# A change to a kernel

A Trainium2 kernel in raw Bass for eight cores. Each change is traced through the code before it is run; then its result is given, and at the end why.

## The inputs

From the reference program:

~~~python
D_MODEL = 1024
BATCH = 1
SEQ = 2048
DEPTH = 2
GRID_W = 64
CTX_LEN = 256
N_EVEN = (DEPTH + 1) // 2
N_ODD = DEPTH // 2
EPS = 1e-6
ROPE_BASE = 10000.0
RET_HEADS = 4
RET_DK = 128
RET_DV = 128
RET_QK_W = RET_HEADS * RET_DK
RET_W = RET_HEADS * RET_DV
RET_CHUNK = 128
POOL_GROUPS = 4
POOL_GC = 128
POOL_W = POOL_GROUPS * POOL_GC
POOL_WINDOWS = (2, 4, 8, 16)
EVEN_IN = 2 * RET_QK_W + 2 * RET_W + 2 * POOL_W
EVEN_OUT = RET_W + POOL_W
DIFF_HEADS = 8
DIFF_DH = 64
DIFF_DV = 2 * DIFF_DH
DIFF_QK_W = DIFF_HEADS * 2 * DIFF_DH
DIFF_W = DIFF_HEADS * DIFF_DV
ODD_IN = 2 * DIFF_QK_W + 2 * DIFF_W
Q_BLOCK = 128
kernel_name = "hybrid_retention_pool_diffattn_prefix_dit"
_drawn_inputs = setup_inputs
def setup_inputs(seed: int = 0) -> dict:
    key = jax.random.key(seed)
    ks = jax.random.split(key, 18)
    f32 = jnp.float32
    d = D_MODEL
    base_decay = jnp.log(-jnp.log1p(-(2.0 ** (-5.0 - jnp.arange(RET_HEADS, dtype=f32)))))
    return {
        "x": jax.random.normal(ks[0], (BATCH, SEQ, d), f32),
        "c": jax.random.normal(ks[1], (BATCH, d), f32),
        "ctx": jax.random.normal(ks[2], (BATCH, CTX_LEN, d), f32),
        "c_ctx": jax.random.normal(ks[3], (d,), f32),
        "ada_w": jax.random.normal(ks[4], (DEPTH, d, 3 * d), f32) * (0.5 * d ** -0.5),
        "ada_b": jax.random.normal(ks[5], (DEPTH, 3 * d), f32) * 0.01,
        "norm_pre": 1.0 + 0.05 * jax.random.normal(ks[6], (DEPTH, d), f32),
        "norm_post": 1.0 + 0.05 * jax.random.normal(ks[7], (DEPTH, d), f32),
        "ev_w_in": jax.random.normal(ks[8], (N_EVEN, d, EVEN_IN), f32) * d ** -0.5,
        "ev_w_out": jax.random.normal(ks[9], (N_EVEN, EVEN_OUT, d), f32) * EVEN_OUT ** -0.5,
        "ret_decay_logit": base_decay[None, None, :] + 0.05 * jax.random.normal(ks[10], (N_EVEN, 2, RET_HEADS), f32),
        "pool_w": jax.random.normal(ks[11], (N_EVEN, POOL_GROUPS, POOL_GC, POOL_GC), f32) * POOL_GC ** -0.5,
        "pool_scale": 1.0 + 0.1 * jax.random.normal(ks[12], (N_EVEN, POOL_W), f32),
        "od_w_in": jax.random.normal(ks[13], (N_ODD, d, ODD_IN), f32) * d ** -0.5,
        "od_w_out": jax.random.normal(ks[14], (N_ODD, DIFF_W, d), f32) * DIFF_W ** -0.5,
        "diff_lambda": 0.1 * jax.random.normal(ks[15], (N_ODD, 4, DIFF_DH), f32),
        "diff_subln": 1.0 + 0.05 * jax.random.normal(ks[16], (N_ODD, DIFF_DV), f32),
    }
def setup_inputs(seed=0):
    import zlib
    import numpy as np
    out = dict(_drawn_inputs(seed))
    spreads = {}
    factors = {'ada_b': 2.869, 'norm_post': 2.847, 'pool_scale': 3.073, 'diff_subln': 3.677}
    for name, (base, spread) in spreads.items():
        noise = np.random.default_rng([zlib.crc32(name.encode()), seed]).standard_normal(out[name].shape)
        drawn = base * np.exp(spread * noise) if base else spread * noise
        out[name] = __import__('jax').numpy.asarray(drawn.astype(out[name].dtype))
    for name, factor in factors.items():
        out[name] = (out[name] * factor).astype(out[name].dtype)
    return out
~~~

## The kernel

This version passes the check below. Parts that the changes do not touch are left out, as marked.

~~~python
import math
from contextlib import ExitStack
import numpy as np
import concourse.bass as bass
from concourse import mybir
F32 = mybir.dt.float32
F32R = mybir.dt.float32r
ALU = mybir.AluOpType
ACT = mybir.ActivationFunctionType
AX = mybir.AxisListType.X
P = 128
D = 1024
KC = D // P
SEQ, CTX = 2048, 256
# ... lines 15 to 17 left out
OWN = SEQ // NCORES
QT = OWN // P
EPS = 1e-6
GRID_W = 64
ROPE_BASE = 10000.0
RH = 4
PG = 4
POOL_WINDOWS = (2, 4, 8, 16)
HALO = 16
EDGE = max(POOL_WINDOWS) // 2
DH = 64
AH = 8
LAM_INIT = 0.8 - 0.6 * math.exp(-0.3 * 1)
# ... lines 31 to 37 stand in the diff
    dict(name="qk0", tiles=(0, NT), src="norm", layer=0, post="rope", rope=0),
    dict(name="vg0", tiles=(0, NT), src="load", layer=0, post="gate"),
    dict(name="pg0", tiles=(0, NT), src="load", layer=0, post="gate"),
    dict(name="out0", tiles=(0, NT), src="load", layer=0, post="residual"),
    dict(name="k1", tiles=(0, NT), src="norm", layer=1, post="rope", rope=1),
    dict(name="v1", tiles=(0, NT), src="load", layer=1, post="copy"),
    dict(name="q1", tiles=(0, QT), src="load", layer=1, post="rope", rope=1, own=True),
# ... lines 45 to 54 left out
    return sum(q["tiles"][1] for q in PASSES[:p] if want(q))
def host_constants():
    rows = np.repeat(np.arange(SEQ // GRID_W), GRID_W).astype(np.float32)
    cols = np.tile(np.arange(GRID_W), SEQ // GRID_W).astype(np.float32)
# ... lines 59 to 75 left out
    dec_cols = np.stack([P - 1 - t, t], 1).astype(np.float32)
# ... lines 77 to 100 left out
def halo_of_groups(halo):
    edges = halo.reshape(2, HALO, 3, PG, P // EDGE, EDGE)[..., ::P // EDGE - 1, :]
    rows = np.zeros((2, HALO, PG, 3, PG, 2, EDGE), np.float32)
# ... lines 104 to 108 left out
def build(nc, A, out):
    def dram(name, shape):
        return nc.dram_tensor(name, shape, F32, kind="Internal").ap()
    hT = [dram("hT0", (NT, P, KC, P)), dram("hT1", (NT, P, KC, P))]
# ... lines 113 to 126 left out
    def weight_chunk(p, k):
        return w_in[p][0].rearrange("(k c) (m n) -> k c m n", c=P, n=D)[k, :, w_col[p], :]
    ctx = ExitStack()
    def sb(name, shape, dt=F32, at=ctx):
        return at.enter_context(nc.sbuf_tensor(name, shape, dt))
    def sem(name):
        return ctx.enter_context(nc.semaphore(name))
    with ctx:
        ident = sb("ident_s", [P, P])
        own_rows = sb("own_rows_s", [P, QT], mybir.dt.uint32)
        cond = sb("cond_s", [P, KC, 2])
        cond_silu = sb("cond_silu", [P, KC, 2])
        npre = sb("npre_s", [P, 2, KC])
        adab = sb("adab_s", [P, 2, 3 * KC])
        shift = sb("shift", [P, 2, KC, 2])
        scale = sb("scale", [P, 2, KC, 2])
# ... lines 143 to 147 left out
        lam_sum = sb("lam_sum", [P, 2])
        lam_exp = sb("lam_exp", [P, 2])
        neg_lam = sb("neg_lam", [P, 2])
        subln = sb("subln_s", [P, 2, P])
        minus_half = sb("minus_half", [P, RH])
        eps_col = sb("eps_col", [P, RH])
# ... lines 154 to 159 stand in the diff
        k_arg = sb("k_arg", [P, 2, RH])
        k_dec = sb("k_dec", [P, 2, RH])
        c_dec = sb("c_dec", [P, 2, RH])
        ss = sb("ss", [P, 2, 1])
        ms = sb("ms", [P, 2, 1])
        rstd = sb("rstd", [P, 2, 1])
        ss2 = sb("ss2", [P, 2, 1])
        ms2 = sb("ms2", [P, 2, 1])
        rstd2 = sb("rstd2", [P, 2, 1])
# ... lines 169 to 177 stand in the diff
        whi[1] = sb("whi1", [P, KC, D], F32R, set1)
# ... lines 179 to 184 stand in the diff
        x_sq = sb("x_sq", [P, D], at=mid)
        rope_in = sb("rope_in", [P, 2, 2 * P], at=mid)
        t_sin_start = nc.sbuf_bytes_remaining
        t_sin = sb("t_sin", [P, D], at=mid)
        yT_hi = sb("yT_hi", [P, KC, P], F32R, mid)
        yT_lo = sb("yT_lo", [P, KC, P], F32R, mid)
        idle_end = nc.sbuf_bytes_remaining
# ... lines 192 to 197 left out
        a_raw = sb("a_raw", [P, 2, KC, P], at=mid)
        a_hi, a_lo = [None, None], [None, None]
# ... lines 200 to 205 left out
        whi[0] = sb("whi0", [P, KC, D], F32R, set0)
        wlo[0] = sb("wlo0", [P, KC, D], F32R, set0)
# ... lines 208 to 284 left out
        w_att = sb("w_att", [P, 2, D], at=att)
        assert nc.sbuf_bytes_remaining >= mid_set0, "attention runs into weight set 0"
        att.close()
        ps = ctx.enter_context(nc.psum_tensor("ps", [P, 8, HB], F32))
        y_ps = [ps[:, 2 * j:2 * j + 2, :] for j in range(2)]
        tp_ps = [ps[:, 4 + 2 * j:6 + 2 * j, :] for j in range(2)]
# ... lines 291 to 298 stand in the diff
        s_mod = sem("s_mod")
        s_fin = sem("s_fin")
        s_diag = sem("s_diag")
        s_gate_ps = sem("s_gate_ps")
        s_gate = sem("s_gate")
        s_more = sem("s_more")
        s_set = sem("s_set")
        s_sete = sem("s_sete")
        s_stage = sem("s_stage")
        s_w_first = [sem(f"s_w_first{c}") for c in range(KC)]
# ... lines 309 to 311 left out
        s_w_hi = sem("s_w_hi")
# ... lines 313 to 322 left out
        s_xn = sem("s_xn")
        s_xT = sem("s_xT")
        s_mo = sem("s_mo")
        s_hi = sem("s_hi")
        s_split = sem("s_split")
        s_mm = sem("s_mm")
# ... lines 329 to 335 left out
        s_hst = [sem(f"s_hst{j}") for j in range(2)]
# ... lines 337 to 355 left out
            n = PASSES[p]["tiles"][1] // 2
# ... lines 357 to 359 left out
            return PASSES[p]["tiles"][1] == QT
# ... lines 361 to 377 left out
        def weights_done(p, c):
            on_dve = split_on_dve(p, c)
            so_far = [(r, i) for r in range(p + 1) for i in range(KC) if (r, i) <= (p, c) and split_on_dve(r, i) == on_dve]
            return (s_w_lo_dve if on_dve else s_w_lo_pool), len(so_far)
# ... lines 382 to 397 left out
            stage_over(e, k)
        def prepared(p):
            return p in (BACK + 1, NP_ - 1)
# ... lines 401 to 469 stand in the diff
                nonlocal n
                n += 1
                ins.then_inc(s_set, 1)
                e.wait_ge(s_set, n)
            e.sem_inc(s_split, 2)
            e.sem_inc(s_mm, 2)
            step(e.memset(minus_half[:, :], -0.5))
            step(e.memset(eps_col[:, :], EPS))
# ... lines 478 to 513 stand in the diff
            e.tensor_tensor(wlo[0][:, c, :], w_first[c], whi[0][:, c, :], ALU.subtract).then_inc(weights_done(0, c)[0], 1)
        c_rows = [x_n[:, :], x_sq[:, :]]
        mod_in = [t_cos[:, :], t_sin[:, :], x_in[:, 1, :]]
        mod_junk = x_in[:, 0, :]
# ... lines 518 to 524 left out
        def sp_conditionings(e):
            e.wait_ge(s_xn, base(MOD_PASS, is_norm))
            for st in range(2):
                e.dma_start(x_in[:, st, :], row_broadcast(A["cond_rows"][st])).then_inc(s_c_in, 16)
# ... lines 529 to 540 left out
        def act_mod(e):
            e.wait_ge(s_c_in, 32)
            e.wait_ge(s_xT, base(MOD_PASS, is_norm))
# ... lines 544 to 556 left out
            if L == PASSES[MOD_PASS]["tiles"][1] - 1:
                dve_mod_end(e)
        def dve_mod_end(e):
            n = 0
            def step(ins):
                nonlocal n
                n += 1
                ins.then_inc(s_fin, 1)
                e.wait_ge(s_fin, n)
            e.wait_ge(s_mod, MOD_COLUMNS)
            for part, dst in enumerate((shift, scale)):
                bias = adab[:, 1, part * KC:(part + 1) * KC].unsqueeze(2).to_broadcast([P, KC, 2])
# ... lines 569 to 579 left out
        def pe_gate(e, g):
# ... lines 581 to 583 left out
            for b in range(2):
                mm = e.matmul(gate_ps[g][:, b, :], ones[:, :], diag[g][:, b * HB:(b + 1) * HB], start=True, stop=True)
# ... lines 586 to 606 left out
        def ge(e, s, v):
            if v > 0:
                e.wait_ge(s, v)
# ... lines 610 to 634 left out
        def pe_back(e, m, j):
# ... lines 636 to 639 left out
            for h in range(RH):
                mm = e.matmul(back_U(j)[:, h, :], back_scaled(j)[:, h, :], x_in[:, j, HB + h * P:HB + (h + 1) * P],
                              start=True, stop=True)
            mm.then_inc(s_b_U, 1)
        def dve_back(e, m, j):
# ... lines 645 to 648 left out
            for h in range(RH):
                ins = e.scalar_tensor_tensor(out=back_state(1 - j)[:, h, :], in0=back_state(j)[:, h, :],
# ... lines 651 to 684 left out
        def sp_weights(e, p, i):
            e.wait_ge(*(weights_done(p, i - W_SLOTS) if i >= W_SLOTS else weights_done(p - 1, i + KC - W_SLOTS)))
            if p == 1 and i == 0:
                for c in (KC - 2, KC - 1):
                    e.wait_ge(*weights_done(0, c))
            e.dma_start(w_raw[:, w_slot(p, i), :], weight_chunk(p, i)).then_inc(s_w_in[w_slot(p, i)], 16)
        def sp_load(e, p, L, i, j, first):
            q = PASSES[p]
            t0 = q["tiles"][0]
            if is_norm(q):
                if not first:
                    e.wait_ge(s_xn, base(p, is_norm) + L - 1)
                if ahead(p):
                    e.wait_ge(s_y, base(p) + j - 1)
                    e.wait_ge(s_st[j], 8 * base(p, lambda r: not keeps_T(r)))
                src = A["x_all"] if q["layer"] == 0 else x1
                e.dma_start(x_in[:, j, :], src.rearrange("(t p) d -> t p d", p=P)[L + t0]).then_inc(s_x_in[j], 16)
                return
            e.wait_ge(s_split, base(p) + L + 1)
            if first and j == 0 and is_norm(PASSES[p - 1]):
                for s in s_hst:
                    e.wait_ge(s, 8 * base(p, is_norm))
            if is_resid(q):
                src = mixT[L]
            else:
                src = hT[q["layer"]][L + t0]
            e.dma_start(a_raw[:, j], src).then_inc(s_a_in[j], 16)
# ... lines 712 to 715 left out
        def sp_late(e, p, L, i, j, first):
            q = PASSES[p]
            t0 = q["tiles"][0]
# ... lines 719 to 724 left out
            if is_resid(q) and p != NP_ - 1:
                if not first:
                    e.wait_ge(s_y, base(p) + L - 1)
                else:
                    e.wait_ge(s_xn, base(p, is_norm))
                src = A["x_all"]
                e.dma_start(x_in[:, j, :], src.rearrange("(t p) d -> t p d", p=P)[L + t0]).then_inc(s_x_in[j], 16)
# ... lines 732 to 738 stand in the diff
                e.wait_ge(s_yTs, base(p, keeps_T) + L + 1)
                if q["name"] == "k1":
                    for x, part in enumerate((yT_hi, yT_lo)):
                        dst = kT1[:, :, x].rearrange("h d (t p) -> t d h p", p=P)[L]
                        e.dma_start(dst, part.bitcast(F32)[:, :, :]).then_inc(s_yst, 16)
                    return
                for dst, part in zip(qT1, (yT_hi, yT_lo)):
                    for x in range(2):
                        rows = dst[:, :, x].rearrange("h d (t p) -> t d h p", p=P)[L]
                        e.dma_start(rows, part.bitcast(F32)[:, :, :]).then_inc(s_yst, 16)
# ... lines 749 to 751 left out
            if last_of_all(p, L):
                rows = out.rearrange("(t p) d -> t p d", p=P)[L]
                e.dma_start(rows[:, half(0)], y[:, half(0)]).then_inc(s_st[j], 16)
                e.wait_ge(s_res, base(p, is_resid) + L + 3)
                e.dma_start(rows[:, half(1)], y[:, half(1)]).then_inc(s_st[1 - j], 16)
# ... lines 757 to 764 left out
            dst = {"qk0": qk0, "vg0": vg0}.get(q["name"])
            if dst is None:
                rows = {"out0": x1, "g1": g1, "out1": out}[q["name"]]
                dst = rows.rearrange("(t p) d -> t p d", p=P)
            e.dma_start(dst[L], y).then_inc(s_st[j], 16)
        def rope_w(q):
            return 2 * P if q["rope"] == 0 else 2 * DH
        def sp_pass(e, p):
            q = PASSES[p]
            nt = q["tiles"][1]
            if p and not early(p) and not ahead(p) and not prepared(p):
                for j in range(2):
                    sp_load(e, p, j, 0, j, True)
            sp_late(e, p, 0, 0, 0, True)
            if is_norm(q):
                sp_store_h(e, p, 0, 0)
            def body(i, first, last):
                for j in range(2):
                    L = 2 * i + j
# ... lines 784 to 790 stand in the diff
                    if last and j == 0 and ahead(p + 1):
                        sp_x_first(e, p + 1)
                    if is_norm(q) and not (last and j == 1):
                        sp_store_h(e, p, L + 1, 1 - j)
                    if last and early(p + 1) and not is_own(p + 1):
                        sp_load(e, p + 1, j, 0, j, True)
# ... lines 797 to 818 left out
        def gather_own(e, p, L):
            for s in s_hst:
                e.wait_ge(s, 8 * base(p, is_norm))
            e.wait_ge(s_split, base(p) + L + 1)
# ... lines 823 to 825 left out
        def gather_x(e, p, L):
            e.wait_ge(s_xn, base(p, is_norm))
            e.indirect_dma_start(x_in[:, L, :], None, x1,
                                 bass.IndirectOffsetOnAxis(ap=own_rows[:, L:L + 1], axis=0)).then_inc(s_own_x[L], 16)
        def weights_lo(e, p, i):
            e.wait_ge(s_w_hi, KC * p + i + 1)
            e.tensor_tensor(wlo[p % 2][:, i, :], w_raw[:, w_slot(p, i), :], whi[p % 2][:, i, :], ALU.subtract)\
                .then_inc(weights_done(p, i)[0], 1)
        def act_weights(e, p, i):
            e.wait_ge(s_mm, 2 + base(p - 1))
            e.wait_ge(s_w_in[w_slot(p, i)], 16 * loads_of_slot(p, i))
            e.activation(whi[p % 2][:, i, :], w_raw[:, w_slot(p, i), :], ACT.Copy).then_inc(s_w_hi, 1)
        def pool_look(e, p, L, j):
            if not is_norm(PASSES[p]):
                return
            nn = base(p, is_norm) + L
            e.wait_ge(s_ss, nn + 1)
            e.tensor_tensor(ms[:, j], ss[:, j], eps_col[:, 0:1], ALU.add).then_inc(s_ms, 1)
            e.wait_ge(s_ms, nn + 1)
            e.tensor_tensor(rstd[:, j], ms[:, j], minus_half[:, 0:1], ALU.pow).then_inc(s_rstd, 1)
        def pool_main(e, p, L, i, j, first):
# ... lines 847 to 849 left out
            if is_rope(q):
                wait_y_out_free(e, p, L, i, j, first)
                e.wait_ge(s_tsin, base(p, is_rope) + L + 1)
                e.tensor_tensor(y_out[:, j, :], t_cos[:, :], t_sin[:, :], ALU.add).then_inc(s_y, 1)
            if is_resid(q):
                nr = base(p, is_resid) + L
                e.wait_ge(s_ss2, nr + 1)
                e.tensor_tensor(ms2[:, j], ss2[:, j], eps_col[:, 0:1], ALU.add).then_inc(s_ms2, 1)
# ... lines 858 to 865 left out
                cols = half(0) if last_of_all(p, L) else slice(0, D)
                e.tensor_tensor(y_out[:, j, cols], t_sin[:, cols], x_in[:, j, cols], ALU.add).then_inc(s_y, 1)
        def pool_pass(e, p):
            nt = PASSES[p]["tiles"][1]
            if p == NP_ - 1:
                for k in range(QT):
                    gather_x(e, p, k)
            if p and not ahead(p):
                pool_look(e, p, 0, 0)
# ... lines 875 to 881 stand in the diff
                    if last and j == 1 and is_own(p + 1) and not is_own(p):
                        for k in range(QT):
                            gather_own(e, p + 1, k)
                    pool_main(e, p, 2 * i + j, i, j, first)
                    if p == BACK and not (last and j == 1):
# ... lines 887 to 895 left out
        def act_square(e, p, i, j):
            x, loaded, count = x_tile(p, i, j)
            e.wait_ge(loaded, count)
            e.activation(x_sq[:, :], x, ACT.Square, scale=D ** -0.5, accum_out=ss[:, j])\
                .then_inc(s_ss, 1)
        def act_norm(e, p, L, j):
            nn = base(p, is_norm) + L
            ge(e, s_xT, nn)
            e.wait_ge(s_rstd, nn + 1)
            e.activation(x_n[:, :], x_tile(p, L // 2, j)[0], ACT.Identity, scale=rstd[:, j]).then_inc(s_xn, 1)
# ... lines 906 to 911 left out
        def act_hi(e, p, L, i, j):
            if is_norm(PASSES[p]):
                e.wait_ge(s_mo, base(p, is_norm) + L + 1)
            elif p == NP_ - 1:
                e.wait_ge(s_Te, place(NU - 1 + L, "o") + 1)
            else:
                if is_own(p):
                    e.wait_ge(s_own_a[j], 16)
                else:
                    e.wait_ge(s_a_in[j], 16 * (base(p, lambda r: is_load(r) and not r.get("own")) // 2 + i + 1))
            e.wait_ge(s_mm, base(p) + L + 1)
            e.activation(a_hi[j][:, :, :], a_raw[:, j], ACT.Copy).then_inc(s_hi, 1)
        def act_main(e, p, L, i, j, first):
# ... lines 925 to 929 left out
                act_yT(e, p - 1, PASSES[p - 1]["tiles"][1] - 1)
            if q["post"] == "gate":
                wait_y_out_free(e, p, L, i, j, first)
                e.wait_ge(s_mm, 2 + base(p) + L + 1)
                e.activation(y_out[:, j, HB:], y[:, HB:], ACT.Silu).then_inc(s_y2, 1)
            if q["post"] == "silu":
                e.wait_ge(s_y, base(p) + L)
                e.wait_ge(s_mm, 2 + base(p) + L + 1)
                e.activation(t_cos[:, :], y, ACT.Silu).then_inc(s_y2, 1)
            if is_resid(q):
                e.wait_ge(s_y, base(p) + L)
                e.wait_ge(s_mm, 2 + base(p) + L + 1)
                e.activation(t_cos[:, :], y, ACT.Square, scale=D ** -0.5, accum_out=ss2[:, j]).then_inc(s_ss2, 1)
        def act_yT(e, p, L):
# ... lines 944 to 946 left out
            e.activation(yT_hi[:, :, :], tp_ps[1].rearrange("p b (k n) -> p (b k) n", n=P), ACT.Copy).then_inc(s_yTh, 1)
        def act_pass(e, p):
            nt = PASSES[p]["tiles"][1]
            if p and not ahead(p) and not early(p) and not prepared(p):
                if is_norm(PASSES[p]):
                    act_square(e, p, 0, 0)
                act_look(e, p, 0, 0, 0, True)
            def body(i, first, last):
                for j in range(2):
                    L = 2 * i + j
                    if short(p) and j == 1:
# ... lines 958 to 964 stand in the diff
                        act_look(e, p, L + 1, i + j, 1 - j, not last)
                    elif early(p + 1):
                        act_look(e, p + 1, 0, 0, 0, True)
                    if p == BACK:
                        act_ret_early(e, L)
                    if last and ahead(p + 1):
# ... lines 971 to 990 left out
        def dve_look(e, p, L, i, j, stream):
            dve_mo(e, p, L, i, j, stream)
            dve_lo(e, p, L, j)
        def dve_mo(e, p, L, i, j, stream):
            q = PASSES[p]
# ... lines 996 to 1002 stand in the diff
                for k in range(KC):
                    last = e.tensor_scalar(a_raw[:, j, k, :], xT[:, k, :], scale[:, l, k, stream:stream + 1],
                                           shift[:, l, k, stream:stream + 1], ALU.mult, ALU.add)
                last.then_inc(s_mo, 1)
        def dve_lo(e, p, L, j):
            e.wait_ge(s_hi, base(p) + L + 1)
            e.tensor_tensor(a_lo[j][:, :, :], a_raw[:, j], a_hi[j][:, :, :], ALU.subtract).then_inc(s_split, 1)
        def dve_main(e, p, L, i, j, first):
# ... lines 1011 to 1014 left out
            if is_rope(q):
# ... lines 1016 to 1018 left out
                e.wait_ge(s_mm, 2 + base(p) + L + 1)
# ... lines 1020 to 1025 left out
                for b in range(2):
                    sv = s[:, :, b, :].unsqueeze(1).to_broadcast([P, D // hd, 2, hd // 4])
                    last = e.tensor_tensor(tv[:, :, :, b, :], yv[:, :, :, 1 - b, :], sv, ALU.mult)
                last.then_inc(s_tsin, 1)
            if q["post"] in ("gate", "copy"):
# ... lines 1031 to 1034 left out
                e.wait_ge(s_mm, 2 + base(p) + L + 1)
                e.tensor_copy(y_out[:, j, 0:w], y[:, 0:w]).then_inc(s_y, 1)
            if q["post"] == "silu":
                wait_y_out_free(e, p, L, i, j, first)
                e.wait_ge(s_y2, base(p, act_reads) + L + 1)
                e.tensor_tensor(y_out[:, j, :].rearrange("p (h d) -> p h d", d=P),
                                t_cos.rearrange("p (h d) -> p h d", d=P),
                                subln[:, 1:2, :].to_broadcast([P, AH, P]), ALU.mult).then_inc(s_y, 1)
            if is_resid(q):
# ... lines 1044 to 1047 left out
                if last_of_all(p, L):
                    for b in range(2):
                        e.scalar_tensor_tensor(out=t_sin[:, half(b)], in0=y[:, half(b)], scalar=rstd2[:, j],
                                               in1=gate_post[:, g, half(b)], op0=ALU.mult, op1=ALU.mult).then_inc(s_res, 1)
# ... lines 1052 to 1056 left out
                e.scalar_tensor_tensor(out=t_sin[:, :], in0=y, scalar=rstd2[:, j], in1=gate_post[:, g, :],
                                       op0=ALU.mult, op1=ALU.mult).then_inc(s_res, 1)
        def dve_yT(e, p, L):
            nT = base(p, keeps_T) + L
            ge(e, s_yst, yT_stored(nT))
            e.wait_ge(s_yTh, nT + 1)
            e.tensor_tensor(yT_lo[:, :, :], tp_ps[1].rearrange("p b (k n) -> p (b k) n", n=P), yT_hi[:, :, :],
                            ALU.subtract).then_inc(s_yTs, 1)
        def dve_pass(e, p):
# ... lines 1066 to 1078 stand in the diff
                for j in range(2):
                    L = 2 * i + j
# ... lines 1081 to 1088 stand in the diff
                        dve_look(e, p, L + 1, i + j, 1 - j, 0 if first and j == 0 else 1)
                    elif early(p + 1) or ahead(p + 1):
                        dve_look(e, p + 1, 0, 0, 0, 0)
                    if p == BACK and not (first and j == 0):
# ... lines 1093 to 1100 left out
                    if p == NP_ - 2 and L == 1:
                        dve_att_early(e)
                    if L and keeps_T(PASSES[p]):
                        dve_yT(e, p, L - 1)
# ... lines 1105 to 1110 stand in the diff
            pairs(p, body)
        def pe_xT(e, p, L):
            nn = base(p, is_norm) + L
            ge(e, s_mo, nn)
            e.wait_ge(s_xn, nn + 1)
            xT = tp_ps[0].rearrange("p b (k n) -> p (b k) n", n=P)
            for k in range(KC):
                last = e.transpose(xT[:, k, :], x_n[:, k * P:(k + 1) * P], ident[:, :])
            last.then_inc(s_xT, 1)
        def pe_yT(e, p, L, j):
# ... lines 1121 to 1124 left out
            for k in range(KC):
                last = e.transpose(y[:, k, :], y_out[:, j, k * P:(k + 1) * P], ident[:, :])
            last.then_inc(s_yTp, 1)
        def pe_tile(e, p, L, j, first, last_tile):
            q = PASSES[p]
            wait_y_ps_free(e, p, L, j, first)
# ... lines 1131 to 1138 stand in the diff
                                      start=(k == 0 and a is a_hi[j] and w is hi),
                                      stop=(k == KC - 1 and a is a_lo[j]))
                if k == 5 and L and keeps_T(q):
                    pe_yT(e, p, L - 1, 1 - j)
                if k == 5 and L == 0 and keeps_T(PASSES[p - 1]):
                    pe_yT(e, p - 1, PASSES[p - 1]["tiles"][1] - 1, 1)
# ... lines 1145 to 1160 left out
            mm.then_inc(s_mm, 1)
            if prepared(p) and L == 0:
                stage_over(e, 2 if p == BACK + 1 else 4)
        def pe_pass(e, p):
            nt = PASSES[p]["tiles"][1]
            if p:
# ... lines 1167 to 1172 stand in the diff
                pe_gate(e, 0)
                pe_gate(e, 1)
        s_rc = sem("s_rc")
        s_rv = sem("s_rv")
# ... lines 1177 to 1226 left out
        def sp_ret_early(e, L):
            if L == 2:
                e.wait_ge(s_gate, len(GATES))
                e.dma_start(rel[:, :, :], A["rel"]).then_inc(s_rc, 16)
                e.dma_start(dec_rows[:, :, :], A["dec_rows"]).then_inc(s_rc, 16)
                load_qk(e, 0, 0)
            if L == NT - 1:
                e.wait_ge(*weights_done(BACK + 1, KC - 1))
                e.dma_start(pool_own[:, :, :, :], A["pool_own"]).then_inc(s_rc, 16)
                e.dma_start(pool_halo[:, :, :, :, :], A["pool_halo"]).then_inc(s_rc, 16)
# ... lines 1237 to 1241 left out
        def act_ret_early(e, L):
            if 3 <= L < 3 + RH:
                e.wait_ge(s_rc, 32)
                for d in range(2):
                    e.activation(e_rel[:, d, L - 3, :], rel[:, d, :], ACT.Exp, scale=log_g[:, d, L - 3:L - 2])
                    ins = e.activation(q_dec[:, d, L - 3, :], dec_rows[:, d, :], ACT.Exp, scale=log_g[:, d, L - 3:L - 2])
# ... lines 1248 to 1256 left out
        def sp_ret(e):
# ... lines 1258 to 1263 left out
            def load_back(c, j):
                step = 1 - c if c < 2 else NT + 1 - c
# ... lines 1266 to 1332 left out
        def dve_ret(e):
            e.memset(fwd_state[:, 0], 0.0).then_inc(s_f_S, 1)
            def body(a, j, v):
# ... lines 1336 to 1342 left out
                if has(a, 1, NT):
                    e.wait_ge(s_f_S, a)
                    e.wait_ge(s_f_U, a)
                    for h in range(RH):
                        ins = e.scalar_tensor_tensor(out=fwd_state[:, j, h, :], in0=fwd_state[:, 1 - j, h, :],
# ... lines 1348 to 1350 left out
                if has(a, 0, NT):
                    e.wait_ge(s_f_qkT, a + 1)
                    for d in range(2):
                        ins = e.tensor_tensor(qT_dec[:, j, d], qkT[:, 0], q_dec[:, d], ALU.mult)
# ... lines 1355 to 1409 left out
        def pe_ret(e):
            def body(a, j, v):
# ... lines 1412 to 1427 left out
                if has(a, 0, NT):
# ... lines 1429 to 1436 left out
                    mm = e.matmul(ends(dT_ps), halo_in[:, j, :], pool_halo[:, v].rearrange("p g n c -> p (g n c)"),
# ... lines 1438 to 1485 left out
        PT_SLOT = (0, 1, 2, 0, 1)
# ... lines 1487 to 1512 left out
        KS = T // KPH
# ... lines 1514 to 1623 left out
        def turn(e, w, j, g):
# ... lines 1625 to 1635 left out
            dst = T_ps[bank(w, g)]
# ... lines 1637 to 1644 left out
        def pe_att(e):
            def scores(u, j, m, between):
# ... lines 1647 to 1651 left out
                for c, (a, b) in enumerate(S_COLS):
# ... lines 1653 to 1664 left out
                    mm = e.matmul(out_, q[:, 1, m, :], k[:, m, a:b], start=False, stop=True)
                    if c != 3:
                        mm.then_inc(s_S, 1)
            def times_v(w, j, g):
# ... lines 1669 to 1673 left out
                for b, kt in enumerate(GROUPS[g]):
                    mm = e.matmul(O_ps, probT[:, PT_SLOT[g], b, :], v_in[:, parity(h), kt, :],
# ... lines 1676 to 1707 left out
        def act_att(e):
# ... lines 1709 to 1720 left out
            def exps(u, j, m):
# ... lines 1722 to 1727 left out
                dst = prob[:, j if m == 0 else 2, :]
# ... lines 1729 to 1752 left out
        def dve_att(e):
# ... lines 1754 to 1758 left out
            def bias(u, j, m):
# ... lines 1760 to 1863 left out
def laid_out(inputs):
    a = {n: np.ascontiguousarray(inputs[n]) for n in _WEIGHTS}
    a["x_all"] = np.concatenate([np.asarray(inputs["ctx"])[0], np.asarray(inputs["x"])[0]])
    cond = np.stack([np.asarray(inputs["c_ctx"]), np.asarray(inputs["c"])[0]])
    a["cond"] = np.ascontiguousarray(cond.reshape(2, KC, P).transpose(2, 1, 0))
    a["npre"] = np.ascontiguousarray(np.asarray(inputs["norm_pre"]).reshape(2, KC, P).transpose(2, 0, 1))
# ... lines 1870 to 1876 stand in the diff
def own_arrays(core, rope1):
    first = CTX + core * OWN
    rows = np.arange(first, first + OWN, dtype=np.uint32).reshape(QT, P)
    return {"own_rows": np.ascontiguousarray(rows.T), "rope1_own": rope1[first // P:first // P + QT] * np.float32(ASCALE)}
def kernel(**inputs):
# ... lines 1882 to 1893 left out
~~~

## The check

Each version is built for the chip and then run in the instruction-level simulator with its race detector on. The run must end, and the outputs must be finite and agree with the reference within bounds. A version can fail by a data race, a semaphore race, a deadlock, NaN or inf, wrong values, a read of memory that it has not written, or a refusal by the build. The simulator fills memory that was never written with NaN and refuses most reads of bytes that still belong to an earlier tile.

## Change 1, to the kernel above

~~~diff
--- before.py
+++ after.py
@@ -31,7 +31,8 @@
 KSCALE = float(P) ** -0.5
 ASCALE = float(DH) ** -0.5
 W_SLOTS = 3
-ADA_SLOTS = 7
+ADA_SLOTS = 6
+RAMP = 2
 Q_SLOTS = 4
 HB = 512
 PASSES = [
@@ -154,6 +155,7 @@
         zero_col = sb("zero_col", [P, 1])
         exp_start = sb("exp_start", [P, 1])
         minus_one = sb("minus_one", [P, 2])
+        adab_one = sb("adab_one", [P, KC])
         dec_cols = sb("dec_cols_s", [P, 2])
         log_g = sb("log_g", [P, 2, RH])
         log_e = sb("log_e", [P, 2, RH])
@@ -169,9 +171,11 @@
         set1 = ExitStack()
         ctx.enter_context(set1)
         setup_bufs = ExitStack()
-        ada = sb("ada", [P, ADA_SLOTS, 2 * D], at=setup_bufs)
+        ada = sb("ada", [P, ADA_SLOTS, KC, 2, P], at=setup_bufs)
         lam_in = sb("lam_in", [P, 4, DH], at=setup_bufs)
         lam_prod = sb("lam_prod", [P, DH], at=setup_bufs)
+        ramp_raw = sb("ramp_raw", [P, RAMP, KC, P], at=setup_bufs)
+        ramp_end = nc.sbuf_bytes_remaining
         setup_bufs.close()
         whi = [None, None]
         wlo = [None, None]
@@ -179,6 +183,7 @@
         wlo[1] = sb("wlo1", [P, KC, D], F32R, set1)
         mid = ExitStack()
         mid_start = nc.sbuf_bytes_remaining
+        assert ramp_end >= mid_start, "the first tiles' rows run past weight set 1"
         x_in = sb("x_in_s", [P, 2, D], at=mid)
         x_n = sb("x_n", [P, D], at=mid)
         x_sq_start = nc.sbuf_bytes_remaining
@@ -291,8 +296,12 @@
         s_const = sem("s_const")
         s_ada = [sem(f"s_ada{j}") for j in range(ADA_SLOTS)]
         s_ada_used = sem("s_ada_used")
-        s_mod_rows = sem("s_mod_rows")
-        s_mod_cols = sem("s_mod_cols")
+        s_r_mod = sem("s_r_mod")
+        s_r_sc = sem("s_r_sc")
+        s_r_raw = sem("s_r_raw")
+        s_r_hi = sem("s_r_hi")
+        s_r_lo = sem("s_r_lo")
+        s_r_xT = sem("s_r_xT")
         s_c_in = sem("s_c_in")
         s_c_rows = sem("s_c_rows")
         s_mod_in = [sem(f"s_mod_in{j}") for j in range(MOD_SLOTS)]
@@ -401,69 +410,101 @@
         N_FIRST, N_MORE = 4, 6
         w_first = [*(w_raw[:, c, :] for c in range(W_SLOTS)), t_cos[:, :], t_sin[:, :], y_out[:, 0, :], y_out[:, 1, :],
                    w_raw[:, 0, :]]
-        mod_rows = a_raw.rearrange("p j k n -> p (j k n)")[0:2, :]
-        mod_ps = ps[0:2, 0:4, :].rearrange("p b n -> p (b n)")
-        mod_cols = ps[:, 0, 0:4 * KC].rearrange("p (b s) -> p b s", s=2)
+        mod_ps = ps[:, 7, 0:4 * KC].rearrange("p (c h s) -> p c h s", h=2, s=2)
+        def ramp_xT(t, c):
+            if t == 0:
+                return ps[:, 4 + c // 4, (c % 4) * P:(c % 4 + 1) * P]
+            return ps[:, 6, (c % 4) * P:(c % 4 + 1) * P]
         def sp_setup(e):
             e.dma_start(cond[:, :, :], A["cond"]).then_inc(s_const, 16)
+            sp_load(e, 0, 0, 0, 0, True)
             e.dma_start(ident[:, :], A["ident"]).then_inc(s_const, 16)
             e.dma_start(npre[:, :, :], A["npre"]).then_inc(s_const, 16)
             e.dma_start(adab[:, :, :], A["adab_cols"]).then_inc(s_const, 16)
-            sp_load(e, 0, 0, 0, 0, True)
-            for k in range(KC):
-                if k >= ADA_SLOTS:
-                    e.wait_ge(s_ada_used, k - ADA_SLOTS + 1)
-                e.dma_start(ada[:, k % ADA_SLOTS, :], A["ada_w0"][k * P:(k + 1) * P, :])\
-                    .then_inc(s_ada[k % ADA_SLOTS], 16)
-                if k == 0:
+            for c in range(KC):
+                if c >= ADA_SLOTS:
+                    e.wait_ge(s_ada_used, c - ADA_SLOTS + 1)
+                e.dma_start(ada[:, c % ADA_SLOTS], A["ada_w0"][c]).then_inc(s_ada[c % ADA_SLOTS], 16)
+                if c == 0:
+                    sp_load(e, 0, 1, 0, 1, True)
+                if c == KC - 1:
+                    e.wait_ge(*weights_done(0, 0))
+                e.dma_start(w_first[c], weight_chunk(0, c)).then_inc(s_w_first[c], 16)
+                if c == 1:
                     e.dma_start(own_rows[:, :], A["own_rows"]).then_inc(s_more, 16)
                     e.dma_start(lam_in[:, :, :], row_broadcast(A["diff_lambda"][0])).then_inc(s_more, 16)
                     e.dma_start(log_e[:, :, :], row_broadcast(A["ret_decay_logit"][0])).then_inc(s_more, 16)
                     e.dma_start(dec_cols[:, :], A["dec_cols"]).then_inc(s_more, 16)
                     e.dma_start(subln[:, 0, :], row_broadcast(A["diff_subln"][0])).then_inc(s_more, 16)
                     e.dma_start(npost[:, :, :], A["npost_cols"]).then_inc(s_more, 16)
-            sp_load(e, 0, 1, 0, 1, True)
-            for k in range(KC):
-                if k == KC - 1:
-                    e.wait_ge(*weights_done(0, 0))
-                e.dma_start(w_first[k], weight_chunk(0, k)).then_inc(s_w_first[k], 16)
+                if c == 5:
+                    sp_load(e, 0, 2, 1, 0, False)
+        LAM_AFTER = 2
         def act_setup(e):
-            def split_first(chunks):
-                for c in chunks:
-                    e.wait_ge(s_w_first[c], 16)
-                    e.activation(whi[0][:, c, :], w_first[c], ACT.Copy).then_inc(s_w_hi, 1)
             e.wait_ge(s_const, 16 * N_FIRST)
             e.activation(cond_silu[:, :, :], cond[:, :, :], ACT.Silu).then_inc(s_sete, 1)
             act_square(e, 0, 0, 0)
             act_norm(e, 0, 0, 0)
-            e.wait_ge(s_set, 9)
-            e.activation(lam_exp[:, :], lam_sum[:, :], ACT.Exp).then_inc(s_sete, 1)
-            e.activation(log_g[:, :, :], log_e[:, :, :], ACT.Exp).then_inc(s_sete, 1)
-            e.wait_ge(s_set, 14)
-            e.activation(c_dec[:, :, :], log_g[:, :, :], ACT.Exp, scale=float(P))
-            e.activation(k_dec[:, :, :], k_arg[:, :, :], ACT.Exp).then_inc(s_sete, 1)
-            e.wait_ge(s_ada_used, KC)
-            e.activation(mod_rows[:, 0:D], mod_ps[:, 0:D], ACT.Copy).then_inc(s_mod_rows, 1)
             act_square(e, 0, 0, 1)
-            split_first(range(1))
-            act_hi(e, 0, 0, 0, 0)
             act_norm(e, 0, 1, 1)
-            split_first(range(1, KC))
-            act_square(e, 0, 1, 0)
+            for c in range(KC):
+                e.wait_ge(s_w_first[c], 16)
+                e.activation(whi[0][:, c, :], w_first[c], ACT.Copy).then_inc(s_w_hi, 1)
+                for t in range(RAMP):
+                    e.wait_ge(s_r_raw, RAMP * c + t + 1)
+                    e.activation(a_hi[t][:, c, :], ramp_raw[:, t, c, :], ACT.Copy).then_inc(s_r_hi, 1)
+                if c == LAM_AFTER:
+                    e.wait_ge(s_set, 10)
+                    e.activation(lam_exp[:, :], lam_sum[:, :], ACT.Exp).then_inc(s_sete, 1)
+                    e.activation(log_g[:, :, :], log_e[:, :, :], ACT.Exp).then_inc(s_sete, 1)
+                    e.wait_ge(s_set, 15)
+                    e.activation(c_dec[:, :, :], log_g[:, :, :], ACT.Exp, scale=float(P))
+                    e.activation(k_dec[:, :, :], k_arg[:, :, :], ACT.Exp).then_inc(s_sete, 1)
+                if c == 5:
+                    act_square(e, 0, 1, 0)
+                if c == KC - 1:
+                    act_norm(e, 0, 2, 0)
+        def pe_ramp_mod(e, c):
+            e.wait_ge(s_ada[c % ADA_SLOTS], 16 * (c // ADA_SLOTS + 1))
+            ge(e, s_r_sc, 2 * c)
+            for h in range(2):
+                for k in range(KC):
+                    mm = e.matmul(mod_ps[:, c, h, :], ada[:, c % ADA_SLOTS, k, h, :], cond_silu[:, k, :],
+                                  start=(k == 0), stop=(k == KC - 1))
+            mm.then_inc(s_ada_used, 1)
+        def pe_ramp_xT(e, t, chunks):
+            e.wait_ge(s_xn, t + 1)
+            for c in chunks:
+                last = e.transpose(ramp_xT(t, c), x_n[:, c * P:(c + 1) * P], ident[:, :])
+            last.then_inc(s_r_xT if chunks[-1] < KC - 1 else s_xT, 1)
+        def pe_ramp_mm(e, t, c):
+            e.wait_ge(s_r_lo, RAMP * c + t + 1)
+            e.wait_ge(*weights_done(0, c))
+            for a, w in ((a_hi[t], whi[0]), (a_hi[t], wlo[0]), (a_lo[t], whi[0])):
+                for b in range(2):
+                    mm = e.matmul(y_ps[t][:, b, :], a[:, c, :], w[:, c, b * HB:(b + 1) * HB],
+                                  start=(c == 0 and a is a_hi[t] and w is whi[0]),
+                                  stop=(c == KC - 1 and a is a_lo[t]))
+            if c == KC - 1:
+                mm.then_inc(s_mm, 1)
         def pe_setup(e):
             e.wait_ge(s_sete, 1)
-            for k in range(KC):
-                if k == KC // 2:
-                    pe_xT(e, 0, 0)
-                e.wait_ge(s_ada[k % ADA_SLOTS], 16 * (k // ADA_SLOTS + 1))
-                for b in range(4):
-                    mm = e.matmul(ps[0:2, b, :], cond_silu[:, k, :], ada[:, k % ADA_SLOTS, b * HB:(b + 1) * HB],
-                                  start=(k == 0), stop=(k == KC - 1))
-                mm.then_inc(s_ada_used, 1)
-            e.wait_ge(s_mod_rows, 2)
-            for b in range(2 * KC):
-                t = e.transpose(mod_cols[:, b, :], mod_rows[:, b * P:(b + 1) * P], ident[0:2, 0:2])
-            t.then_inc(s_mod_cols, 1)
+            pe_ramp_xT(e, 0, range(KC))
+            pe_ramp_mod(e, 0)
+            pe_ramp_xT(e, 1, range(4))
+            for c in range(1, KC):
+                pe_ramp_mod(e, c)
+                if c == 5:
+                    e.wait_ge(s_r_raw, RAMP * 4)
+                    pe_ramp_xT(e, 1, range(4, KC))
+                if c < KC - 1:
+                    for t in range(RAMP):
+                        pe_ramp_mm(e, t, c - 1)
+            for t in range(RAMP):
+                for c in (KC - 2, KC - 1):
+                    pe_ramp_mm(e, t, c)
+                if t == 0:
+                    pe_xT(e, 0, RAMP)
         def dve_setup(e):
             n = 0
             def step(ins):
@@ -478,36 +519,62 @@
             step(e.memset(ones[:, :], 1.0))
             step(e.memset(zero_col[:, :], 0.0))
             step(e.memset(minus_one[:, :], -1.0))
-            e.wait_ge(s_more, 16 * N_MORE)
-            for m in range(2):
-                step(e.tensor_tensor(lam_prod[:, :], lam_in[:, 2 * m, :], lam_in[:, 2 * m + 1, :], ALU.mult))
-                step(e.tensor_reduce(lam_sum[:, m:m + 1], lam_prod[:, :], AX.X, ALU.add))
-            e.wait_ge(s_sete, 2)
-            step(e.tensor_tensor(neg_lam[:, 1:2], lam_exp[:, 1:2], lam_exp[:, 0:1], ALU.subtract))
-            step(e.tensor_scalar(neg_lam[:, 0:1], neg_lam[:, 1:2], 1.0, -LAM_INIT, ALU.mult, ALU.add))
-            step(e.tensor_scalar(subln[:, 1, :], subln[:, 0, :], 1.0 - LAM_INIT, None, ALU.mult))
-            e.wait_ge(s_sete, 3)
-            step(e.tensor_scalar(log_g[:, :, :], log_g[:, :, :], -1.0, None, ALU.mult))
-            for d in range(2):
-                ins = e.tensor_scalar(k_arg[:, d, :], log_g[:, d, :], dec_cols[:, d:d + 1], None, ALU.mult)
-            step(ins)
-            e.wait_ge(s_sete, 4)
-            step(e.tensor_scalar(k_dec[:, :, :], k_dec[:, :, :], KSCALE, None, ALU.mult))
-            e.wait_ge(s_ada_used, KC)
-            e.tensor_copy(mod_rows[:, D:], mod_ps[:, D:]).then_inc(s_mod_rows, 1)
-            e.wait_ge(s_mod_cols, 1)
-            cols = ps[:, 0, 0:4 * KC].rearrange("p (h k s) -> p h k s", h=2, k=KC)
-            for h, dst in enumerate((shift, scale)):
-                bias = adab[:, 0, h * KC:(h + 1) * KC].unsqueeze(2).to_broadcast([P, KC, 2])
-                step(e.tensor_tensor(dst[:, 0], cols[:, h], bias, ALU.add))
-            step(e.scalar_tensor_tensor(out=scale[:, 0], in0=scale[:, 0], scalar=1.0,
-                                        in1=npre[:, 0].unsqueeze(2).to_broadcast([P, KC, 2]),
-                                        op0=ALU.add, op1=ALU.mult))
+            e.wait_ge(s_const, 16 * N_FIRST)
+            step(e.tensor_scalar(adab_one[:, :], adab[:, 0, KC:2 * KC], 1.0, None, ALU.add))
+            def lam():
+                e.wait_ge(s_more, 16 * N_MORE)
+                for m in range(2):
+                    step(e.tensor_tensor(lam_prod[:, :], lam_in[:, 2 * m, :], lam_in[:, 2 * m + 1, :], ALU.mult))
+                    step(e.tensor_reduce(lam_sum[:, m:m + 1], lam_prod[:, :], AX.X, ALU.add))
+                e.wait_ge(s_sete, 2)
+                step(e.tensor_tensor(neg_lam[:, 1:2], lam_exp[:, 1:2], lam_exp[:, 0:1], ALU.subtract))
+                step(e.tensor_scalar(neg_lam[:, 0:1], neg_lam[:, 1:2], 1.0, -LAM_INIT, ALU.mult, ALU.add))
+                step(e.tensor_scalar(subln[:, 1, :], subln[:, 0, :], 1.0 - LAM_INIT, None, ALU.mult))
+                e.wait_ge(s_sete, 3)
+                step(e.tensor_scalar(log_g[:, :, :], log_g[:, :, :], -1.0, None, ALU.mult))
+                for d in range(2):
+                    ins = e.tensor_scalar(k_arg[:, d, :], log_g[:, d, :], dec_cols[:, d:d + 1], None, ALU.mult)
+                step(ins)
+                e.wait_ge(s_sete, 4)
+                step(e.tensor_scalar(k_dec[:, :, :], k_dec[:, :, :], KSCALE, None, ALU.mult))
+            for c in range(KC):
+                e.wait_ge(s_ada_used, c + 1)
+                e.tensor_scalar(shift[:, 0, c, :], mod_ps[:, c, 0, :], adab[:, 0, c:c + 1], None, ALU.add)\
+                    .then_inc(s_r_sc, 1)
+                e.scalar_tensor_tensor(out=scale[:, 0, c, :], in0=mod_ps[:, c, 1, :], scalar=adab_one[:, c:c + 1],
+                                       in1=npre[:, 0, c:c + 1].to_broadcast([P, 2]),
+                                       op0=ALU.add, op1=ALU.mult).then_inc(s_r_sc, 1)
+                e.wait_ge(s_r_sc, 2 * (c + 1))
+                for t in range(RAMP):
+                    if t == 0:
+                        e.wait_ge(s_xT, 1)
+                    elif c < 4:
+                        e.wait_ge(s_r_xT, 1)
+                    else:
+                        e.wait_ge(s_xT, 2)
+                    e.tensor_scalar(ramp_raw[:, t, c, :], ramp_xT(t, c), scale[:, 0, c, 0:1], shift[:, 0, c, 0:1],
+                                    ALU.mult, ALU.add).then_inc(s_r_raw, 1)
+                if c == KC - 1:
+                    e.wait_ge(s_r_raw, RAMP * KC)
+                    e.sem_inc(s_mo, RAMP)
+                if c % 2 == 0:
+                    first_lo(e, c)
+                for t in range(RAMP):
+                    e.wait_ge(s_r_hi, RAMP * c + t + 1)
+                    e.tensor_tensor(a_lo[t][:, c, :], ramp_raw[:, t, c, :], a_hi[t][:, c, :], ALU.subtract)\
+                        .then_inc(s_r_lo, 1)
+                if c == LAM_AFTER:
+                    lam()
+            e.sem_inc(s_hi, RAMP)
+            e.wait_ge(s_r_lo, RAMP * KC)
+            e.sem_inc(s_split, RAMP)
         def pool_setup(e):
             e.wait_ge(s_set, 2)
             pool_look(e, 0, 0, 0)
             pool_look(e, 0, 1, 1)
             for c in range(1, KC, 2):
+                if c == KC - 1:
+                    pool_look(e, 0, 2, 0)
                 first_lo(e, c)
         def first_lo(e, c):
             e.wait_ge(s_w_hi, c + 1)
@@ -732,7 +799,8 @@
         def sp_store_h(e, p, L, j):
             q = PASSES[p]
             e.wait_ge(s_mo, base(p, is_norm) + L + 1)
-            e.dma_start(hT[q["layer"]][L], a_raw[:, j]).then_inc(s_hst[j], 16)
+            rows = ramp_raw[:, L] if p == 0 and L < RAMP else a_raw[:, j]
+            e.dma_start(hT[q["layer"]][L], rows).then_inc(s_hst[j], 16)
         def sp_store(e, p, L, j):
             q = PASSES[p]
             if keeps_T(q):
@@ -784,7 +852,7 @@
                     if p == BACK + 1 and L == 0:
                         e.wait_ge(s_f_rst, 16 * NT)
                         e.wait_ge(s_f_pst, 16 * NT)
-                    if not last:
+                    if not last and not (p == 0 and L == 0):
                         sp_load(e, p, L + 2, i + 1, j, False)
                     if last and j == 1 and p == MOD_PASS - 1:
                         sp_conditionings(e)
@@ -875,7 +943,7 @@
                 pool_look(e, p, 1, 1)
             def body(i, first, last):
                 for j in range(2):
-                    if not last:
+                    if not last and not (p == 0 and 2 * i + j == 0):
                         pool_look(e, p, 2 * i + j + 2, j)
                     elif ahead(p + 1):
                         pool_look(e, p + 1, j, j)
@@ -958,7 +1026,10 @@
                         for c in chunks_split(p, i, j):
                             act_weights(e, p + 1, c)
                     if p == 0 and L == 0:
-                        act_hi(e, p, 1, 0, 1)
+                        act_hi(e, p, 2, 1, 0)
+                        act_square(e, p, 1, 1)
+                    elif p == 0 and L == 1:
+                        pass
                     elif p == BACK + 1 and L == 0:
                         pass
                     elif not (last and j == 1):
@@ -996,7 +1067,7 @@
             if is_norm(q):
                 nn = base(p, is_norm) + L
                 l = q["layer"]
-                if nn >= 2:
+                if nn >= RAMP + 2:
                     e.wait_ge(s_hst[j], 16 * (base(p, is_norm) // 2 + i))
                 e.wait_ge(s_xT, nn + 1)
                 xT = tp_ps[0].rearrange("p b (k n) -> p (b k) n", n=P)
@@ -1066,13 +1137,7 @@
             if p == 3:
                 e.wait_ge(s_gate, len(GATES))
             if p == 0:
-                dve_mo(e, 0, 0, 0, 0, 0)
-                first_lo(e, 0)
-                dve_lo(e, 0, 0, 0)
-                for c in range(2, KC, 2):
-                    first_lo(e, c)
-                    if c == 2:
-                        dve_mo(e, 0, 1, 0, 1, 0)
+                dve_mo(e, 0, RAMP, 1, 0, 1)
             elif not early(p) and not ahead(p) and not prepared(p):
                 dve_look(e, p, 0, 0, 0, 0)
             def body(i, first, last):
@@ -1081,8 +1146,8 @@
                     if short(p) and j == 1:
                         for c in chunks_split(p, i, j):
                             weights_lo(e, p + 1, c)
-                    if p == 0 and L == 0:
-                        dve_lo(e, 0, 1, 1)
+                    if p == 0 and L < RAMP:
+                        pass
                     elif p == BACK + 1 and L == 0:
                         pass
                     elif not (last and j == 1):
@@ -1105,6 +1170,8 @@
                     if L == 0 and keeps_T(PASSES[p - 1]):
                         dve_yT(e, p - 1, PASSES[p - 1]["tiles"][1] - 1)
                     dve_main(e, p, L, i, j, first)
+                    if p == 0 and L == 0:
+                        dve_lo(e, 0, RAMP, 0)
             if p == BACK:
                 e.wait_ge(s_xn, base(p, is_norm))
                 e.memset(x_sq[:, 0:HB], 0.0).then_inc(s_b_S, 1)
@@ -1131,8 +1198,6 @@
             e.wait_ge(s_split, 2 + base(p) + L + 1)
             hi, lo = whi[p % 2], wlo[p % 2]
             for k in range(KC):
-                if p == 0 and L == 0:
-                    e.wait_ge(*weights_done(0, k))
                 for a, w in ((a_hi[j], hi), (a_hi[j], lo), (a_lo[j], hi)):
                     for b in range(2):
                         mm = e.matmul(y_ps[j][:, b, :], a[:, k, :], w[:, k, b * HB:(b + 1) * HB],
@@ -1167,6 +1232,8 @@
                 e.wait_ge(*weights_done(p, KC - 1))
             def body(i, first, last):
                 for j in range(2):
+                    if p == 0 and 2 * i + j < RAMP:
+                        continue
                     pe_tile(e, p, 2 * i + j, j, first, last and j == 1)
             pairs(p, body)
             if p == MOD_PASS:
@@ -1870,7 +1937,8 @@
     a["adab_cols"] = np.ascontiguousarray(np.asarray(inputs["ada_b"]).reshape(2, 3 * KC, P).transpose(2, 0, 1))
     a["npost_cols"] = np.ascontiguousarray(np.asarray(inputs["norm_post"]).reshape(2, KC, P).transpose(2, 0, 1))
     a["cond_rows"] = cond
-    a["ada_w0"] = np.ascontiguousarray(np.asarray(inputs["ada_w"])[0, :, :2 * D])
+    ada_w0 = np.asarray(inputs["ada_w"])[0, :, :2 * D].reshape(KC, P, 2, KC, P)
+    a["ada_w0"] = np.ascontiguousarray(ada_w0.transpose(3, 1, 0, 2, 4))
     a["ada_wT"] = np.ascontiguousarray(np.asarray(inputs["ada_w"]).transpose(0, 2, 1))
     a.update(host_constants())
     return a
~~~

### Trace

1. The diff, in order.
- `ADA_SLOTS` goes 7 to 6; `RAMP = 2`; new `adab_one` [P,8].
- `ada` becomes [P,6,8,2,128]; `ramp_raw` [P,2,8,128] joins `setup_bufs`, with an assert.
- Semaphores `s_r_mod` to `s_r_xT` replace `s_mod_rows` and `s_mod_cols`.
- `mod_ps` moves to bank 7; `ramp_xT` uses banks 4 and 5 (t=0) and bank 6 (t=1).
- The setups of all five engines are rewritten chunk by chunk; tile 2 is loaded, squared, normed and transposed in setup.
- `sp_store_h` reads `ramp_raw` for tiles 0 and 1. The pass-0 loops skip that work, and `dve_mo` waits on `s_hst` from nn=4.
- `pe_pass` skips tiles 0 and 1; the host reorders `ada_w0`.

2. Space. `ada` takes 6×8192 = 49152 B, `lam_in` 1024, `lam_prod` 512, `ramp_raw` 8192: 58880 B. Set 1 is 2×32768 = 65536 B, so the assert holds. `adab_one` costs 32 B.

3. Layout. The reshape gives (k,p,h,c,n) and `transpose(3, 1, 0, 2, 4)` gives (c,p,k,h,n), matching `ada[:, slot, k, h, :]`. The stationary operand is [128 contraction, 128 n], the moving one [128,2], the output [n,2]. Scale is (mod + (bias+1))·npre, the old value. Each new DVE instruction has at most one PSUM tensor input, and the outputs are in SBUF.

4. Bank 7: can PE write chunk c+1 while DVE reads chunk c? PE does `ge(e, s_r_sc, 2 * c)`; for c=1 it needs 2, both DVE reads of chunk 0, and for c=7 it needs 14. DVE reads after `s_ada_used >= c+1`. A start matmul clears only the written bits of the bank, not the data (the Trainium skill's PSUM page); the h=0 group is finished before h=1 starts, so nothing is lost.

5. Bank 6. The first half of tile 1 raises `s_r_xT` to 1, and DVE reads it for c=0..3. PE writes the second half after `e.wait_ge(s_r_raw, RAMP * 4)`, which is 8, the last read of c=3. DVE at c=4, t=1 waits `s_xT` 2. Is that a cycle? PE reaches that point after `pe_ramp_mod(5)`, which needs `s_r_sc` 10; DVE supplies it at c=4 before its raws. Before it, PE runs `pe_ramp_mm(t, 3)`, which needs `s_r_lo` 8, from the DVE trip c=3. It is no cycle.

6. Banks 4 and 5. `pe_xT(e, 0, RAMP)` waits `s_mo` 2. DVE raises that after `s_r_raw >= 16`, so all tile-0 reads are over.

7. Counters in setup. Steps: five memsets, `adab_one` = 6, four lam steps = 10, three more = 13, `log_g` 14, `k_arg` 15. ACT waits 10 and 15, shifted by one as needed. `lam()` runs on DVE at c=2 after `a_lo` of c=2; ACT reaches its wait after `a_hi` of c=2, so each finds the other. `s_more` 96 comes from loads issued at c=1.

8. SP. Chunks 6 and 7 of `ada` wait `s_ada_used` 1 and 2. Tile 2's load waits `s_xn` 1, so the norm of tile 0 has read `x_in[0]`. Chunk 7 of the weights waits the split of chunk 0 before reusing `w_raw[0]`. None of these waits for a later SP instruction.

9. Pool. `pool_look(e, 0, 2, 0)` waits `s_ss` 3, from ACT after c=5. That ACT work needs `s_r_raw` 12, and hence DVE c=5, which needs `s_r_lo` nowhere and PE's mod 5. Pool has by then done chunks 1, 3 and 5, which PE needs. Only chunk 7 waits behind this look, and ACT c=7 does not wait for chunk 7's low part before the norm of tile 2.

10. Accumulation. The loop c=1..6 multiplies chunks 0..5, then each tile takes 6 and 7. `start` is set only at c=0 on the high/high pair, and y banks 0-1 and 2-3 are separate. `s_mm` reaches 3 and 4 beyond the initial 2.

11. `s_hi` has two raisers. DVE does `sem_inc(s_hi, RAMP)`; could ACT's increment for tile 2 come first and satisfy the wait for 3 wrongly? `act_hi(e, 0, 2, 1, 0)` waits `s_mo` 3, which `dve_mo(e, 0, RAMP, ...)` raises after DVE passed that increment. `s_split` becomes 4 after `s_r_lo` 16, then 5 from `dve_lo(e, 0, RAMP, 0)`; `pe_tile` for L=2 waits 5.

12. `a_hi[0]` and `a_lo[0]` reuse. `act_hi` for tile 2 also waits `s_mm` 3, so PE is done with tile 0; `dve_lo` follows through `s_hi`. `a_raw[0]` and `a_raw[1]` first get data at tiles 2 and 3; at L=4 the wait is `s_hst[0] >= 32`, covering the stores of tiles 0 and 2.

13. Set-1 aliasing. ACT lost `e.wait_ge(s_ada_used, KC)`, yet `act_weights(1, ...)` writes over `ada`. ACT waited `s_r_raw` 16 in setup, and DVE's c=7 raws come after `s_ada_used` 8. `weights_lo` follows `s_w_hi`. `ramp_raw` lies at bytes 50688 to 58880, inside `wlo[1]` chunks 4 to 6. Can these be written before the stores of tiles 0 and 1 end? The chunk schedule is not printed. The stores are seen by DVE at tiles 4 and 5 and passed to ACT through `s_mo`; nine pairs for eight chunks would put chunk 4 later than that.

14. ACT at L=0 now runs the square of tile 3, needing SP's load at L=1, behind SP's L=0 work. If that includes storing y of tile 0, it needs `s_y`, thus Pool, thus `dve_main`. The printed rope lines there need PE's `s_mm` 3 and no ACT result. A weight split at L=0 waiting on ACT could close a loop; those lines are left out and no printed line shows it. `dve_lo` for tile 2 needs `act_hi`, which stands before the square.

15. Continuity. Square 3 and `act_hi` 2 are done at L=0, look 3 at L=2; DVE's look 3 is at L=2; Pool's look 3 is at L=1. `pe_xT` of tile 2 is done in setup; the issue of tile 3 inside `pe_tile(2)` is in left-out lines, consistent with the old setup issuing only tile 0.

16. Every printed wait is met and the data agree. The riskiest access is the DMA reading `ramp_raw` under `wlo[1]`, closed by `if nn >= RAMP + 2` with its `s_hst` wait, given the chunk schedule. The residual risk is a loop or a race in left-out lines. The forecast is a pass.

Verdict before the run: it passes the check (chance of passing: 77 in 100).

### Result

The version passed the check. It also gave the right result on a Trainium2 chip.

## Why change 1 passed

A near version failed with a data race:

~~~text
PsumBankConflict: PSUM bank conflict (core 0): DVE READ(ps) and the earlier PE WRITE(ps) both use PSUM bank 7, partitions 0-31, and nothing orders them: the earlier instruction is PE instruction #35 and engine DVE is only synchronized with PE instructions through #24.
Prior Instruction I-3287 :  PE Matmult out=[dt.float32@ps_set+3588:[[4096, 128], [1, 2]]] in=[dt.float32@cond_silu_set+12:[[16, 128], [1, 2]], dt.float32@ada_set+3584:[[12288, 128], [1, 128]]] start_tensor_calc=False stop_tensor_calc=False tile_size=(128, 128) tile_position=(0, 0) 
[cut]
~~~

From that version to this one:

~~~diff
--- before.py
+++ after.py
@@ -467,4 +467,5 @@
         def pe_ramp_mod(e, c):
             e.wait_ge(s_ada[c % ADA_SLOTS], 16 * (c // ADA_SLOTS + 1))
+            ge(e, s_r_sc, 2 * c)
             for h in range(2):
                 for k in range(KC):
~~~

The tightest place is PSUM bank 7. All eight chunks' modulation columns share it through `mod_ps`, so without a wait PE could write chunk c+1 while DVE reads chunk c. The columns are disjoint, but the Trainium skill's PSUM page says that two engines on one bank and 32-partition quadrant collide whatever the address. Different columns therefore do not help.

`ge(e, s_r_sc, 2 * c)` holds PE until DVE's two reads of every earlier chunk have counted.

The near version differs by that line alone, and its message fits. The write at `ps_set+3588` is element 4 of bank 7, which starts at 7×512 = 3584. That is chunk 1, shift half. `ada_set+3584` is slot 1, k = 6, as is `cond_silu_set+12`.

PE #24 is the last matmul of chunk 0: 8 transposes plus 16 matmuls. DVE knew that much from `e.wait_ge(s_ada_used, c + 1)`. Four transposes and seven matmuls later comes #35. The DVE reader is the shift or scale instruction of chunk 0, since only these read bank 7 before DVE waits for chunk 1; the part of the message shown does not name which.

In bank 6, `e.wait_ge(s_r_raw, RAMP * 4)` holds PE's second half of tile 1 behind DVE's reads of the first half.

The trace in hindsight. The forecast was right. Step 4 decided it: it named bank 7 and the line that orders the reads.

Step 1 overstates at "The setups of all five engines are rewritten": `pool_setup` gains only the look for tile 2.

Step 2 is false at "`lam_prod` 512": [P, 64] in fp32 is 256 B, so "58880 B" is 58624 B. The assert still holds against 65536.

Step 13 is false at "bytes 50688 to 58880": the range is 50432 to 58624. It still lies in `wlo[1]` chunks 4 to 6.

Steps 13, 14 and 15 rested on left-out lines: the chunk schedule ("nine pairs for eight chunks" is a guess), the y store and the transpose of tile 3. The pass settles that the checker met neither a loop nor a race there. The chip gave the right result too.

To carry over. When a change packs many small matmul results into one PSUM bank and drains them piece by piece, check that each later PE write waits for the other engine's earlier reads of that bank and quadrant, even at disjoint columns.
